# A change to a kernel

A Trainium2 kernel in raw Bass. Each change is traced through the code before it is run; then its result is given, and at the end why.

## The inputs

From the reference program:

~~~python
D_MODEL = 1024
BATCH = 1
SEQ = 512
DEPTH = 2
DEC_BATCH = 8
DEC_SEQ = 16
PAST_LEN = 512
CHUNK = 64
N_EVEN = (DEPTH + 1) // 2
N_ODD = DEPTH // 2
HEAD_DIM = 64
MIX_WIDTH = D_MODEL
FOX_WIDTH = MIX_WIDTH // 2
FOX_HEADS = FOX_WIDTH // HEAD_DIM
RW_WIDTH = MIX_WIDTH - FOX_WIDTH
RW_HEADS = RW_WIDTH // HEAD_DIM
W_LORA = 64
A_LORA = 64
G_LORA = 128
FOX_COLS = 3 * FOX_WIDTH + FOX_HEADS
RW_OFF_W = 3 * RW_WIDTH
RW_OFF_A = RW_OFF_W + W_LORA
RW_OFF_G = RW_OFF_A + A_LORA
RW_COLS = RW_OFF_G + G_LORA
EVEN_IN = FOX_COLS + RW_COLS
Q_BLOCK = 128
GM_CHUNK = 128
GM_GROUPS = 8
GM_WIDTH = D_MODEL
GM_GDIM = GM_WIDTH // GM_GROUPS
D_FF = 2816
FFN_RES_SCALE = 0.5
RMS_EPS = 1e-6
LN_EPS = 1e-5
GN_EPS = 64e-5
kernel_name = 'fox_rwkv7_gmlp_streaming_step'
~~~

The reference program's inputs, by name, type and shape:

~~~text
x_prompt: float32 [1, 512, 1024]
x_sample: float32 [8, 16, 1024]
cache_fox_k: float32 [1, 8, 512, 8, 64]
cache_fox_v: float32 [1, 8, 512, 8, 64]
cache_fox_logf: float32 [1, 8, 512, 8]
state_rwkv: float32 [1, 8, 8, 64, 64]
state_rwkv_shift: float32 [1, 8, 1, 1792]
norm_g: float32 [2, 6, 1024]
ffn_w_in: float32 [2, 2, 1024, 5632]
ffn_w_out: float32 [2, 2, 2816, 1024]
even_w_in: float32 [1, 1024, 3336]
fox_bf: float32 [1, 8]
rw_mu: float32 [1, 1792]
rw_w0: float32 [1, 512]
rw_w2: float32 [1, 64, 512]
rw_a0: float32 [1, 512]
rw_a2: float32 [1, 64, 512]
rw_g2: float32 [1, 128, 512]
rw_kk: float32 [1, 512]
rw_ka: float32 [1, 512]
rw_rk: float32 [1, 8, 64]
rw_ln_g: float32 [1, 512]
rw_ln_b: float32 [1, 512]
even_w_out: float32 [1, 1024, 1024]
gm_w_in: float32 [1, 1024, 2048]
gm_ln_g: float32 [1, 1024]
gm_ln_b: float32 [1, 1024]
gm_w_s: float32 [1, 8, 128, 128]
gm_b_s: float32 [1, 8, 128]
gm_w_out: float32 [1, 1024, 1024]
~~~

## The kernel

This version passes the check below. Parts that the changes do not touch are left out, as marked.

~~~python
import math
from contextlib import ExitStack
import concourse.bass as bass
from concourse import mybir
F32 = mybir.dt.float32
F32R = mybir.dt.float32r
ALU = mybir.AluOpType
ACT = mybir.ActivationFunctionType
AX = mybir.AxisListType.X
P = 128
D = 1024
KD = D // P
SEQ = 512
NSEQ, NEW = 8, 16
TT = SEQ // P + NSEQ * NEW // P
TOK = TT * P
# ... lines 17 to 21 left out
FOXH, HEAD = 8, 64
FOXW = FOXH * HEAD
# ... lines 24 to 29 left out
TURN_BANKS = (6, 0, 6, 4, 6)
TURN_AT = ((0, 7), (1, 5))
RING = TAIL = 7
# ... lines 33 to 40 stand in the diff
        out[name] = slice(at, at + n)
        at += n
    return out, at
ATT_AT, ATT_N = columns(ATT)
# ... lines 45 to 92 left out
def before(stage, what):
    total = 0
    for name, counts in STAGES.items():
        if name == stage:
            return total
        total += counts[what]
    raise KeyError(stage)
def build(nc, io):
    ctx = ExitStack()
    with ctx:
        def sb(name, shape, dt=F32):
            return ctx.enter_context(nc.sbuf_tensor(name, shape, dt))
        def sem(name):
            return ctx.enter_context(nc.semaphore(name))
# ... lines 107 to 116 left out
        norm_buf = sb("norm_buf", [P, 4 * D])
        g_post, g_pre = norm_buf[:, 0:D], norm_buf[:, D:2 * D]
        squares = [norm_buf[:, 2 * D:3 * D], norm_buf[:, 3 * D:4 * D]]
        xn_buf = sb("xn_buf", [P, 2 * D])
        xn = [xn_buf[:, 0:D], xn_buf[:, D:2 * D]]
        stat = sb("stat", [P, 8, TT])
        ident = sb("ident", [P, P])
# ... lines 124 to 134 left out
        with ExitStack() as even:
# ... lines 136 to 139 left out
            logf = eb("logf", [P, TT, FOXH])
            with ExitStack() as fox:
                def fb(name, shape, dt=F32):
                    return fox.enter_context(nc.sbuf_tensor(name, shape, dt))
                qk = fb("qk", [P, 8, TOK])
                vtok = fb("vtok", [P, TT, FOXW])
                att_const = fb("att_const", [P, ATT_N])
                rmax, nmax = fb("rmax", [P, 8]), fb("nmax", [P, 8])
                esum, rsum = fb("esum", [P, 8]), fb("rsum", [P, 8])
                f_raw = fb("f_raw", [P, KD, FOXH])
                f_hi = fb("f_hi", [P, KD, FOXH], F32R)
                f_lo = fb("f_lo", [P, KD, FOXH], F32R)
# ... lines 152 to 161 stand in the diff
                rw_const = wb("rw_const", [P, RWC_N])
                par = wb("par", [P, 34])
                shift = wb("shift", [P, NSEQ * 14])
# ... lines 165 to 175 left out
        with ExitStack() as odd:
            def ob(name, shape):
                return odd.enter_context(nc.sbuf_tensor(name, shape, F32))
            u_cols = ob("u_cols", [P, KD, TOK])
            ws, ws_t = ob("ws", [P, KD, P]), ob("ws_t", [P, KD, P])
            ws_new, ws_new_t = ob("ws_new", [P, KD, P]), ob("ws_new_t", [P, KD, P])
            ln_g, ln_b = ob("ln_g", [P, D]), ob("ln_b", [P, D])
# ... lines 183 to 193 stand in the diff
        c_rows = norm_buf[:, :].rearrange("p (h c) -> p h c", c=SEQ)
# ... lines 195 to 206 stand in the diff
        def level_mask(lv):
            return rwc["levels"][:, (lv - 1) * P:lv * P]
        par_rows, shift_rows = rows_raw[0:34, 0:P], rows_raw[0:NSEQ * 14, P:2 * P]
        t0, t1, t2, t3, t4, t5, t6, t7, t8, t9 = (yflat[:, 512 * i:512 * i + 512] for i in range(10))
        gram = yflat[:, 0:4096].rearrange("p (h c) -> p h c", h=8)
        t_inv = yflat[:, 4096:5120]
# ... lines 213 to 224 left out
        ps = ctx.enter_context(nc.psum_tensor("ps", [P, 8, 512], F32))
        s_x = [sem(f"x{t}_loaded") for t in range(TT)]
# ... lines 227 to 231 left out
        s_pair_read = [sem("gate_read"), sem("up_read")]
# ... lines 233 to 247 left out
        s_xnew = sem("x_updated")
# ... lines 249 to 251 left out
        s_alo = sem("act_lo_written")
        s_store, s_rsp = sem("y_stored"), sem("prompt_state_stored")
# ... lines 254 to 260 stand in the diff
            "scores", "scores_with_bias", "exponentials", "row_sum_inverse", "sum_diagonals"))
        s_pt, s_pta, s_ptd, s_o, s_oh, s_ol = (sem(n) for n in (
            "prob_turned", "prob_t_by_act", "prob_t_by_dve", "fox_out", "fox_hi", "fox_lo"))
        s_rwc, s_par, s_st = sem("rw_loaded"), sem("rw_parameters"), sem("states_loaded")
        s_rwd, s_rwa, s_rwe, s_rwp = (sem(f"rw_{n}_steps") for n in ("dve", "act", "pe", "pool"))
        s_gm, s_ws0, s_wt, s_wt_read = (sem(n) for n in (
            "spatial_loaded", "ws_new_cleared", "spatial_turned", "spatial_read"))
# ... lines 268 to 283 stand in the diff
        def halves(buf, k):
            if isinstance(k, int):
                return buf[:, k, :].rearrange("p (a b) -> p a b", a=2)
            return buf[:, bass.ds(k, 1), :].rearrange("p o (a b) -> p (o a) b", a=2)
# ... lines 288 to 291 left out
        def sp_row(sp, i, base, half_base, src):
            sp.wait_ge(s_row_lo, base + i + 1)
            sp.dma_start(row_raw[i % 2][:, :], src).then_inc(s_row_raw[i % 2], 16)
        def act_split_pair(act, c, n):
            act.wait_ge(s_pair_raw[c], (n + 1) * 16)
            act.wait_ge(s_pair_mm[c], n + 1)
            act.activation(pair_hi[c][:, :, :], pair_raw[c][:, :, :], ACT.Copy).then_inc(s_pair_hi[c], 1)
# ... lines 299 to 304 left out
        def act_split_row(act, i, base, half_base):
            n = ring(base)
            act.wait_ge(s_row_raw[i % 2], (half_base + i // 2 + 1) * 16)
            if base + i >= n:
                act.wait_ge(s_row_mm, base + max(0, i - n + 1))
            act.activation(row_hi[i % n][:, :], row_raw[i % 2][:, :], ACT.Copy).then_inc(s_row_hi, 1)
        def dve_split_row(dve, i, base):
            n = ring(base)
            dve.wait_ge(s_row_hi, base + i + 1)
            dve.tensor_tensor(row_lo[i % n][:, :], row_raw[i % 2][:, :], row_hi[i % n][:, :].bitcast(F32),
                              ALU.subtract).then_inc(s_row_lo, 1)
        def pe_pair(pe, n):
            for c in range(2):
                pe.wait_ge(s_pair_lo[c], n + 2)
                pe.wait_ge(s_pair_read[c], n + 1)
# ... lines 320 to 327 left out
        def pe_first_pair(pe, n, m=None):
            for c in range(2):
                pe.wait_ge(s_pair_lo[c], n + 2)
                pe.wait_ge(s_pair_read[c], n + 1)
# ... lines 332 to 348 left out
        def pe_rows(pe, kt, groups, base, group_base, left_hi, left_lo, left_ready, m=None):
            def products(g, k, t):
                i, bank = g * kt + k, (ODD_BANKS if g % 2 else EVEN_BANKS)[t]
                n = ring(base)
                for w, a in ((row_hi, left_hi), (row_hi, left_lo), (row_lo, left_hi)):
                    mm = pe.matmul(ps[:, bank, :], a[:, k, t * P:(t + 1) * P], w[i % n][:, :],
                                   start=(k == 0 and w is row_hi and a is left_hi),
                                   stop=(k == kt - 1 and w is row_lo))
                if t == TT - 1:
                    mm.then_inc(s_row_mm, 1)
                elif k == kt - 1:
                    mm.then_inc(s_out, 1)
            for g in range(groups):
                by_row = kt - TAIL if m is not None and g == groups - 1 else kt
                for k in range(by_row):
                    pe.wait_ge(s_row_lo, base + g * kt + k + 3)
# ... lines 365 to 372 left out
                if by_row < kt:
                    for t in range(TT):
                        for k in range(by_row, kt):
                            if t == 0:
                                pe.wait_ge(s_row_lo, base + g * kt + k + 3)
# ... lines 378 to 382 left out
        def wait_output(eng, g, t, kt, base, group_base):
            if t < TT - 1:
                eng.wait_ge(s_out, (group_base + g) * (TT - 1) + t + 1)
            else:
                eng.wait_ge(s_row_mm, base + (g + 1) * kt)
        def splits_and_outputs(kt, groups, split, evict, last=True):
# ... lines 389 to 509 left out
        def act_root_ahead(act, m, s):
# ... lines 511 to 520 left out
            act.activation(stat[:, 4, s:s + 1], stat[:, 3, s:s + 1], ACT.Sqrt, bias=eps[:, 0:1],
                           scale=1 / D).then_inc(s_rt[1], 1)
# ... lines 523 to 537 left out
        def act_norm(act, m, scale, groups):
            first = 10 * (m - 1)
            for s in range(TT):
# ... lines 541 to 549 left out
                act.activation(stat[:, 1, s:s + 1], stat[:, 6, s:s + 1], ACT.Sqrt, bias=stat[:, 7, s:s + 1],
                               scale=1 / D / scale ** 2).then_inc(s_rt[0], 1)
# ... lines 552 to 640 left out
        NQ, NQK, NRW = 2, 4, 7
# ... lines 642 to 679 left out
        def act_even_in(act):
# ... lines 681 to 701 left out
            act.activation(f_tmp[:, :, :], logf[:, :, :], ACT.Abs).then_inc(s_fa, 1)
            act.wait_ge(s_fa, 1)
            act.activation(f_tmp[:, :, :], f_tmp[:, :, :], ACT.Exp, scale=-1.0).then_inc(s_fa, 1)
            act.wait_ge(s_fa, 2)
            act.activation(f_tmp[:, :, :], f_tmp[:, :, :], ACT.Ln, bias=1.0).then_inc(s_fa, 1)
        def dve_even_in(dve):
# ... lines 708 to 712 left out
            def tile(n, dst, last, scale=None):
# ... lines 714 to 716 left out
                if scale is None:
                    dve.tensor_copy(dst, wide(2)).then_inc(s_pair_read[1], 1)
                else:
                    dve.tensor_scalar(dst, wide(2), scale, None, ALU.mult).then_inc(s_pair_read[1], 1)
# ... lines 721 to 732 left out
            dve.tensor_copy(f_rows.rearrange("p (a b) -> p a b", a=2), ps[0:FOXH, 6:8, 0:HALF]).then_inc(s_f_read, 1)
# ... lines 734 to 739 left out
            for t in range(TT):
                wait_output(dve, 0, t, KD, r0, g0)
                dve.tensor_copy(vtok[:, t, :], ps[:, EVEN_BANKS[t], :]).then_inc(s_evict, 1)
            dve.wait_ge(s_fa, 3)
            dve.wait_ge(s_z, 1)
            dve.scalar_tensor_tensor(out=logf[:, :, :], in0=logf[:, :, :], scalar=0.0, in1=f_tmp[:, :, :],
                                     op0=ALU.min, op1=ALU.subtract).then_inc(s_logf, 1)
# ... lines 747 to 760 left out
        def dve_even_outputs(dve):
            dve.wait_ge(s_pair_read[0], before("even_in", 0) + NQK + NRW + 1)
            dve.wait_ge(s_pair_read[1], before("even_in", 0) + NQK + NRW + 1)
            dve.tensor_copy(last_cols[:, :, 0:1], rw[:, :, SEQ:SEQ + 1]).then_inc(s_last, 1)
# ... lines 765 to 774 left out
        def sp_even_outputs(sp):
            sp.wait_ge(s_evict, (before("even_in", 2) + 1) * TT + 1)
# ... lines 777 to 784 left out
            sp.wait_ge(s_logf, 1)
            store(sp, io["fl_p"][0, 0].rearrange("(t p) h -> p t h", p=P), logf[:, 0:4, :])
            store(sp, io["fl_s"][0].rearrange("s t h -> (s t) h"), logf[:, 4, :])
        def pe_prompt_c(pe):
            pe.wait_ge(s_att_const, 16)
            pe.wait_ge(s_logf, 1)
            pe.wait_ge(s_kt_read, TT + 2)
            for t in range(4):
                mm = pe.matmul(ps[0:FOXH, 1, t * P:SEQ], logf[:, t, :], tri_ones[:, 0:SEQ - t * P],
                               start=(t == 0), stop=(t == 3))
# ... lines 795 to 801 stand in the diff
        def pe_prompt_rows(pe):
# ... lines 803 to 809 stand in the diff
                act.activation(c_rows[:, h, :], ps[:, h, :], ACT.Copy).then_inc(s_cra, 1)
        PSTEPS = 16
# ... lines 812 to 814 left out
        def act_prompt(act):
            def exponentials(n):
                p, qt, kl, b = pstep(n)
                for h in range(2):
# ... lines 819 to 821 left out
                    act.activation(prob[n % 2][h][:, 0:kl], prob[n % 2][h][:, 0:kl], ACT.Exp,
                                   bias=nmax[:, b + h:b + h + 1], scale=-1.0,
                                   accum_out=esum[:, b + h:b + h + 1]).then_inc(s_ex, 1)
            exponentials(0)
            for n in range(PSTEPS + 1):
# ... lines 827 to 833 left out
                if n < PSTEPS:
# ... lines 835 to 838 left out
                    act.activation(prob_t[0][:, 0:kl], ps[:, 4, 0:kl], ACT.Copy).then_inc(s_pta, 1)
        def dve_prompt(dve):
            def biased(n):
                p, qt, kl, b = pstep(n)
                for h in range(2):
# ... lines 844 to 846 left out
                    dve.tensor_tensor_reduce(out=prob[n % 2][h][:, 0:kl], in0=ps[:, b + h, 0:kl],
                                             in1=c_rows[:, 2 * p + h, 0:kl], scale=1.0, scalar=3e38,
                                             op0=ALU.add, op1=ALU.min,
                                             accum_out=nmax[:, b + h:b + h + 1]).then_inc(s_bs, 1)
            def diagonals(n):
                b = pstep(n)[3]
                dve.wait_ge(s_ex, 2 * n + 2)
                dve.reciprocal(rsum[:, b:b + 2], esum[:, b:b + 2]).then_inc(s_rs, 1)
# ... lines 855 to 863 left out
            for n in range(PSTEPS + 1):
                if n + 1 < PSTEPS:
                    biased(n + 1)
                if n >= 1:
# ... lines 868 to 870 left out
                    dve.tensor_tensor(act_lo[:, p, cols], ps[:, 6 + (n - 1) % 2, 0:P],
                                      act_hi[:, p, cols].bitcast(F32), ALU.subtract).then_inc(s_ol, 1)
# ... lines 873 to 880 left out
        def pe_prompt(pe):
            def scores(n):
                p, qt, kl, b = pstep(n)
                if n >= 2:
                    pe.wait_ge(s_bs, 2 * n - 2)
                for h in range(2):
                    rows = slice(64 * h, 64 * h + 64)
                    pe.matmul(ps[:, b + h, 0:kl], qk[rows, p, qt * P:(qt + 1) * P], qk[rows, 4 + p, 0:kl],
                              start=True, stop=False)
                for h in range(2):
                    pe.matmul(ps[:, b + h, qt * P:kl], ident[:, :], causal, start=False, stop=True)\
                      .then_inc(s_sc, 1)
            def turn(n):
                p, qt, kl, b = pstep(n)
                pe.wait_ge(s_dg, n + 1)
                for h in range(2):
                    if n:
                        pe.wait_ge(s_ptd if h else s_pta, n)
                    for k in range(qt + 1):
                        mm = pe.matmul(ps[:, 4 + h, k * P:(k + 1) * P], prob[n % 2][h][:, k * P:(k + 1) * P],
                                       sum_diag[n % 2][:, h, :], start=True, stop=True)
                    mm.then_inc(s_pt, 1)
            def outputs(n):
                p, qt, kl, b = pstep(n)
                pe.wait_ge(s_pta, n + 1)
                pe.wait_ge(s_ptd, n + 1)
                if n >= 2:
                    pe.wait_ge(s_ol, n - 1)
                for k in range(qt + 1):
                    for h in range(2):
                        mm = pe.matmul(ps[64 * h:64 * h + 64, 6 + n % 2, 0:P],
                                       vtok[:, k, p * P + 64 * h:p * P + 64 * h + 64],
                                       prob_t[h][:, k * P:(k + 1) * P], start=(k == 0), stop=(k == qt))
                mm.then_inc(s_o, 1)
            pe.wait_ge(s_cra, FOXH // 2)
            pe.wait_ge(s_crd, FOXH // 2)
            scores(0)
            for n in range(PSTEPS + 1):
                if n + 1 < PSTEPS:
                    scores(n + 1)
                if n >= 1:
# ... lines 922 to 1098 stand in the diff
            return v.rearrange("p (k o) -> p k o", o=1).broadcast_to([P, n, c])
        def same(v, n):
            return v.rearrange("p (o c) -> p o c", o=1).broadcast_to([P, n, v.shape[-1]])
# ... lines 1102 to 1114 left out
        def stepper(eng, signal, steps, kind):
            names = steps["streams" if kind == "streams" else "prompt"]
            at = [0]
            def to(place):
                if kind == "ahead" and place > at[0]:
                    eng.wait_ge(signal, at[0] + 1)
                    eng.sem_inc(signal, place - at[0])
                    at[0] = place
            def step(ins, name):
                assert names[at[0]] == name, (names[at[0]], name)
                ins.then_inc(signal, 1)
                at[0] += 1
            return step, lambda name: to(names.index(name)), lambda: to(len(names))
# ... lines 1128 to 1133 stand in the diff
                src = io[name][0]
                if name == "rw_rk":
                    src = src.rearrange("h d -> (h d)")
# ... lines 1137 to 1156 left out
            for h in range(2):
                store(sp, io["rs_s"][0].rearrange("s (p h) v k -> h v (s p) k", h=2)[h],
# ... lines 1159 to 1165 stand in the diff
            act.wait_ge(s_par, 1)
            act.activation(par[:, :], ps[:, 0, 0:34], ACT.Copy)
            act.activation(shift[:, :], ps[:, 0, 128:240], ACT.Copy).then_inc(s_par, 1)
# ... lines 1169 to 1220 left out
        def dve_decay_ahead(dve, N, step, streams):
            D, A, E, L = N
# ... lines 1223 to 1305 left out
        def dve_rwkv_tile(dve, tile, streams, to_streams):
            D, A, E, L = tile_counts(tile, streams)
# ... lines 1308 to 1334 left out
            last = levels(streams)[-1]
# ... lines 1336 to 1343 left out
            if streams:
                for h in range(2):
                    rows = slice(64 * h, 64 * h + 64)
# ... lines 1347 to 1382 left out
            if streams:
                for h in range(8):
                    rows = slice(64 * (h % 2), 64 * (h % 2) + 64)
# ... lines 1386 to 1393 left out
        def act_rwkv_tile(act, tile, streams, to_streams):
            D, A, E, L = tile_counts(tile, streams)
# ... lines 1396 to 1422 left out
            else:
                for c in range(2):
                    act.wait_ge(s_rwe, E(f"r{c}"))
                    rows = slice(64 * c, P)
                    step(act.activation(r1[rows, :], ps[rows, 0, :], ACT.Copy), f"r{c}")
                    act.wait_ge(s_rwe, E(f"u{c}"))
                    rows = slice(64 * c, 64 * c + 64)
# ... lines 1430 to 1433 left out
                for h in range(2):
                    rows = slice(64 * h, 64 * h + 64)
# ... lines 1436 to 1459 left out
        def pool_rwkv_tile(pool, tile, streams, to_streams):
            D, A, E, L = tile_counts(tile, streams)
# ... lines 1462 to 1477 left out
        def pe_rwkv_tile(pe, tile, streams, to_streams):
            D, A, E, L = tile_counts(tile, streams)
# ... lines 1480 to 1495 left out
            for h in range(8):
                rows = slice(64 * (h % 2), 64 * (h % 2) + 64)
# ... lines 1498 to 1512 left out
            last = levels(streams)[-1]
# ... lines 1514 to 1582 left out
            else:
                for c in range(2):
# ... lines 1585 to 1601 left out
                    rows = slice(64 * c, 64 * c + 64)
# ... lines 1603 to 1637 left out
        def sp_mixer_out(sp, stage, w, load_next, first=0, last=OUT_N * KD):
# ... lines 1639 to 1717 left out
        def act_gmlp(act):
# ... lines 1719 to 1748 left out
            for t in range(TT):
                act.wait_ge(s_gated, t + 1)
                act.activation(act_hi[:, :, t * P:(t + 1) * P], gated[t % 2], ACT.Copy).then_inc(s_ghi, 1)
# ... lines 1752 to 1805 left out
        def _(sp):
# ... lines 1807 to 1833 left out
            for t in range(TT):
                sp.wait_ge(s_xnew, 5 * (NORMS - 1) + t + 1)
# ... lines 1836 to 1841 left out
        def _(pool):
            pool.memset(ident[:, :], 0.0).then_inc(s_const, 1)
# ... lines 1844 to 1847 left out
            pool.memset(eps[:, 1:2], 0.0).then_inc(s_const, 1)
            pool.wait_ge(s_const, 3)
# ... lines 1850 to 1862 stand in the diff
            for m in (2, 3, 4):
                pool_norm(pool, m)
            pool.wait_ge(s_xnew, 5 * 4)
            pool.memset(ws_new[:, :, :], 0.0).then_inc(s_ws0, 1)
            pool_norm(pool, 5)
            pool_norm(pool, 6)
        @block.scalar
# ... lines 1870 to 1877 stand in the diff
            act_even_in(act)
            act_prompt_rows(act)
# ... lines 1880 to 1897 left out
        def _(dve):
            dve.sem_inc(s_rwd, 1)
            dve.sem_inc(s_pair_lo[0], 1)
            dve.sem_inc(s_pair_lo[1], 1)
            dve.sem_inc(s_pair_read[1], 1)
# ... lines 1903 to 1910 stand in the diff
            dve_even_outputs(dve)
            dve_prompt_c(dve)
# ... lines 1913 to 1924 left out
        @block.tensor
        def _(pe):
# ... lines 1927 to 1934 stand in the diff
            pe_ffn(pe, 0, 0, 1)
            pe_even_in(pe)
# ... lines 1937 to 1954 left out
OUTS = {"y_prompt": (1, SEQ, D), "y_sample": (NSEQ, NEW, D), "fk_p": (1, 1, SEQ, FOXH, HEAD),
# ... lines 1956 to 1958 left out
        "gv_s": (1, NSEQ, NEW, D)}
def att_constants():
    import numpy as np
    s, t = np.arange(P)[:, None], np.arange(P)[None, :]
    c = np.zeros((P, ATT_N), np.float32)
# ... lines 1964 to 1973 stand in the diff
    s, t = np.arange(P)[:, None], np.arange(P)[None, :]
    c = np.zeros((P, RWC_N), np.float32)
    for name, chunk in (("tril_p", 64), ("tril_s", NEW)):
        block = s // chunk == t // chunk
        c[:, RWC_AT[name]] = np.concatenate([block & (s < t), block & (s <= t)], 1)
# ... lines 1979 to 1998 left out
    arrays, io = {}, {}
    for name, a in given.items():
        arrays[f"in_{name}_dram"] = a
        io[name] = nc.dram_tensor(f"in_{name}_dram", a.shape, _mybir.dt.from_np(a.dtype), kind="ExternalInput").ap()
    for i, (name, shape) in enumerate(OUTS.items()):
        io[name] = nc.dram_tensor(f"out_{i}_dram", shape, _mybir.dt.float32, kind="ExternalOutput").ap()
# ... lines 2005 to 2007 left out
~~~

## The check

Each version is built for the chip and then run in the instruction-level simulator with its race detector on. The run must end, and the outputs must be finite and agree with the reference within bounds. A version can fail by a data race, a semaphore race, a deadlock, NaN or inf, wrong values, a read of memory that it has not written, or a refusal by the build. The simulator fills memory that was never written with NaN and refuses most reads of bytes that still belong to an earlier tile.

## Change 1, to the kernel above

~~~diff
--- before.py
+++ after.py
@@ -33,8 +33,7 @@
 FFN = (FF_CHUNKS * FF_K, FF_CHUNKS * OUT_N * FF_K, FF_CHUNKS * OUT_N)
 STAGES = {"ffn0": FFN, "even_in": (11, KD, 1), "even_out": (0, OUT_N * KD, OUT_N), "ffn1": FFN, "ffn2": FFN,
           "gm_in": (KD // 2, OUT_N * KD, OUT_N), "gm_out": (0, OUT_N * KD, OUT_N), "ffn3": FFN, "end": (0, 0, 0)}
-ATT = {"tri_ones": 512, "tri_streams": P, "causal": P, "sel8": FOXH, "minus_ones": P,
-       "minus_heads": P}
+ATT = {"tri_ones": 512, "tri_streams": P, "causal": P}
 def columns(table):
     at, out = 0, {}
     for name, n in table.items():
@@ -152,10 +151,13 @@
                 f_tmp = fb("f_tmp", [P, TT, FOXH])
                 bf_all = fb("bf_all", [P, FOXH])
                 pair_cols = fb("pair_cols", [P, 8, P])
-                qk_new = head_rows = pair_cols
-                f_cache = [fb(f"f_cache{i}", [P, 4, FOXH]) for i in range(2)]
-                q_rows = fb("q_rows", [P, 656])
-                c8 = fb("c8", [FOXH, SEQ])
+                head_rows = pair_cols
+                q_blocks = pair_cols[:, :, :].rearrange("p b (k c) -> p b k c", k=4)
+                logf_all = fb("logf_all", [P, NSEQ * FOXH])
+                f_all = fb("f_all", [P, 4, NSEQ * FOXH])
+                sel_all = fb("sel_all", [NSEQ * FOXH, NSEQ, P])
+                c8_buf = fb("c8", [P, SEQ])
+                c8, k_new = c8_buf[0:FOXH, :], c8_buf[:, :].rearrange("p (k c) -> p k c", k=4)
             with ExitStack() as wkv:
                 def wb(name, shape, dt=F32):
                     return wkv.enter_context(nc.sbuf_tensor(name, shape, dt))
@@ -183,11 +185,9 @@
             bs, bs_new = ob("bs", [1, KD, P]), ob("bs_new", [1, KD, P])
             ln_stat = ob("ln_stat", [P, 6, TT])
         gated = [xn[i].rearrange("p (g t) -> p g t", t=P) for i in range(2)]
-        f_rows = q_rows[0:FOXH, 0:TOK]
+        f_rows = xn_buf[0:FOXH, 0:TOK]
         att = {n: att_const[:, ATT_AT[n]] for n in ATT}
-        tri_ones, tri_streams, causal, sel8 = (att[n] for n in ("tri_ones", "tri_streams", "causal", "sel8"))
-        sel8 = sel8[0:FOXH]
-        minus_ones, minus_heads = att["minus_ones"], att["minus_heads"][0:FOXH]
+        tri_ones, tri_streams, causal = (att[n] for n in ("tri_ones", "tri_streams", "causal"))
         yflat = y[:, :, :].rearrange("p t d -> p (t d)")
         ktok = yflat[:, 0:TT * FOXW].rearrange("p (t c) -> p t c", c=FOXW)
         last_rows = yflat[0:9, 2560:2560 + 14 * P]
@@ -195,12 +195,12 @@
         prob = [[xn_buf[:, 1024 * i + 512 * h:1024 * i + 512 * h + 512] for h in range(2)] for i in range(2)]
         prob_t = [pair_raw[h][:, 0:4, :].rearrange("p k c -> p (k c)") for h in range(2)]
         sum_diag = [pair_raw[0][:, 4 + 2 * i:6 + 2 * i, :] for i in range(2)]
-        v_cache = [yflat[:, 2048 * i:2048 * i + 2048].rearrange("p (a c) -> p a c", c=FOXW) for i in range(2)]
-        k_cache = [norm_buf[:, 2048 * i:2048 * i + 2048].rearrange("p (a c) -> p a c", c=FOXW) for i in range(2)]
         new_mask = yflat[:, 4096:5120].rearrange("p (b c) -> p b c", c=P)
+        k_cache, v_cache = ([buf[:, 2048 * i:2048 * i + 2048].rearrange("p (a c) -> p a c", c=FOXW)
+                             for buf in (yflat, norm_buf)] for i in range(2))
         kt_cache = [pair_raw[i][:, :, :].rearrange("p (a k) c -> p a (k c)", a=2) for i in range(2)]
         prob2, prob_t2 = xn_buf[:, 0:TOK], xn_buf[:, TOK:2 * TOK]
-        c_stream = xn_buf[0:FOXH, 2 * TOK:3 * TOK]
+        c_all, out2 = xn_buf[0:NSEQ * FOXH, 2 * TOK:3 * TOK], xn_buf[:, 3 * TOK:3 * TOK + P]
         rwc = {n: rw_const[:, RWC_AT[n]] for n in RWC}
         tril_p, tril_s, two_heads, reset_p, reset_s, stream_rows = (rwc[n] for n in (
             "tril_p", "tril_s", "two_heads", "reset_p", "reset_s", "stream_rows"))
@@ -254,7 +254,7 @@
         s_f_raw, s_f_hi, s_f_split, s_f_mm = (sem(n) for n in ("f_raw_loaded", "f_hi_written", "f_split", "f_products"))
         s_att_const, s_z, s_fa, s_logf = (sem(n) for n in ("att_const_loaded", "f_logits", "f_functions", "logf_done"))
         s_rw0, s_last, s_kt, s_kt_read = (sem(n) for n in ("rw_zeroed", "last_cols_copied", "k_turned", "k_read"))
-        s_c, s_c8, s_qrow0 = sem("c_summed"), sem("c8_copied"), sem("q_rows_cleared")
+        s_c, s_c8 = sem("c_summed"), sem("c8_copied")
         s_hr0, s_hr = sem("head_rows_cleared"), sem("head_rows_set")
         s_cr, s_cra, s_crd = sem("c_rows"), sem("c_rows_by_act"), sem("c_rows_by_dve")
         s_sc, s_bs, s_ex, s_rs, s_dg = (sem(n) for n in (
@@ -268,16 +268,16 @@
         s_mean, s_vsq, s_vroot, s_vinv, s_vgain, s_v, s_new_v = (sem(n) for n in (
             "v_mean", "v_squares", "v_root", "v_inverse", "v_times_gain", "v_normalised", "new_v_stored"))
         s_spatial, s_gated, s_ghi, s_glo = (sem(n) for n in ("spatial_products", "gated", "gated_hi", "gated_lo"))
-        s_qkn, s_f_read = sem("qk_new_copied"), sem("f_rows_copied")
+        s_f_read, s_fall, s_call, s_callr = (sem(n) for n in (
+            "f_rows_copied", "f_all_loaded", "c_all_summed", "c_all_read"))
+        s_sel0, s_sel, s_qb0, s_qkn = (sem(n) for n in ("sel_all_cleared", "sel_all_set", "q_blocks_cleared", "qk_new_set"))
         s_kc = [sem(f"k_cache{i}_loaded") for i in range(2)]
         s_vc = [sem(f"v_cache{i}_loaded") for i in range(2)]
-        s_fc = [sem(f"f_cache{i}_loaded") for i in range(2)]
-        s_mx2, s_rs2 = sem("row_max2"), sem("row_sum_inverse2")
-        s_tk, s_c2, s_kta, s_ktd, s_cs, s_q2 = (sem(n) for n in (
-            "cache_turned", "c2_summed", "kt01_read", "kt23_read", "c2_read", "q_rows_set"))
-        s_sc2, s_nm2, s_ex2, s_pm2, s_pt2, s_ptr2, s_o2, s_oh2, s_ol2 = (sem(n + "2") for n in (
-            "scores", "minus_max", "exponentials", "probabilities", "prob_turned", "prob_t_read", "fox_out", "fox_hi",
-            "fox_lo"))
+        s_tk, s_kta, s_ktd = (sem(n) for n in ("cache_turned", "kt01_read", "kt23_read"))
+        s_sc2, s_mn2, s_ex2, s_rs2, s_pt2, s_ptr2 = (sem(n + "2") for n in (
+            "scores", "minimum", "exponentials", "row_sum_inverse", "prob_turned", "prob_t_read"))
+        s_o2, s_on2, s_ot2, s_oh2, s_ol2 = (sem(n + "2") for n in (
+            "products", "products_scaled", "products_turned", "fox_hi", "fox_lo"))
         block = ctx.enter_context(nc.Block())
         def wide(b):
             return ps[:, b:b + 2, 0:HALF]
@@ -795,7 +795,7 @@
             mm.then_inc(s_c, 1)
         def dve_prompt_c(dve):
             dve.wait_ge(s_c, 1)
-            dve.tensor_copy(c8[:, :], ps[0:FOXH, 1, :]).then_inc(s_c8, 1)
+            dve.tensor_copy(c8, ps[0:FOXH, 1, :]).then_inc(s_c8, 1)
             for h in range(1, FOXH, 2):
                 dve.wait_ge(s_cr, h + 1)
                 dve.tensor_copy(c_rows[:, h, :], ps[:, h, :]).then_inc(s_crd, 1)
@@ -803,7 +803,7 @@
             pe.wait_ge(s_hr, 1)
             pe.wait_ge(s_c8, 1)
             for h in range(FOXH):
-                pe.matmul(ps[:, h, :], head_rows[0:FOXH, h, :], c8[:, :], start=True, stop=True).then_inc(s_cr, 1)
+                pe.matmul(ps[:, h, :], head_rows[0:FOXH, h, :], c8, start=True, stop=True).then_inc(s_cr, 1)
         def act_prompt_rows(act):
             for h in range(0, FOXH, 2):
                 act.wait_ge(s_cr, h + 1)
@@ -922,177 +922,210 @@
                     outputs(n - 1)
                 if n < PSTEPS:
                     turn(n)
-        def after(n, lag=0):
-            return n + (3 - lag)
         flat = ps[:, :, :].rearrange("p b c -> p (b c)")
         def sp_streams(sp):
+            for b in range(NSEQ):
+                sp.dma_start(f_all[:, :, FOXH * b:FOXH * b + FOXH],
+                             io["cache_fox_logf"][0, b].rearrange("(t p) h -> p t h", p=P)).then_inc(s_fall, 16)
             sp.wait_ge(s_store, sum(stores))
-            sp.wait_ge(s_ol, PSTEPS)
             sp.dma_start(new_mask, io["new_mask"].rearrange("p (b c) -> p b c", c=P)).then_inc(s_att_const, 16)
-            with sp.Fori(0, NSEQ // 2) as i:
-                for slot in range(2):
-                    b = 2 * i + slot
-                    one = lambda a: a[0, bass.ds(b, 1)]
-                    sp.wait_ge(s_tk, after(b, 2))
-                    sp.dma_start(k_cache[slot][:, :, :],
-                                 one(io["cache_fox_k"]).rearrange("o (t p) h d -> p (o t) (h d)", p=P))\
-                      .then_inc(s_kc[slot], 16)
-                    sp.wait_ge(s_c2, after(b, 2))
-                    sp.dma_start(f_cache[slot][:, :, :],
-                                 one(io["cache_fox_logf"]).rearrange("o (t p) h -> p (o t) h", p=P))\
-                      .then_inc(s_fc[slot], 16)
-                    sp.wait_ge(s_o2, after(b, 2))
-                    sp.dma_start(v_cache[slot][:, :, :],
-                                 one(io["cache_fox_v"]).rearrange("o (t p) h d -> p (o t) (h d)", p=P))\
-                      .then_inc(s_vc[slot], 16)
+            for b in range(NSEQ):
+                slot = b % 2
+                if b == 1:
+                    sp.wait_ge(s_ol, PSTEPS)
+                if b >= 2:
+                    sp.wait_ge(s_tk, 2 * (b - 1))
+                sp.dma_start(k_cache[slot], io["cache_fox_k"][0, b].rearrange("(t p) h d -> p t (h d)", p=P))\
+                  .then_inc(s_kc[slot], 16)
+                if b >= 2:
+                    sp.wait_ge(s_o2, b - 1)
+                sp.dma_start(v_cache[slot], io["cache_fox_v"][0, b].rearrange("(t p) h d -> p t (h d)", p=P))\
+                  .then_inc(s_vc[slot], 16)
         def pe_streams(pe):
-            def keys(i, slot):
-                b = 2 * i + slot
-                pe.wait_ge(s_kc[slot], 16 * i + 16)
-                pe.wait_ge(s_kta, after(b, 1))
-                pe.wait_ge(s_ktd, after(b, 1))
-                for p in (1, 2, 3, 0):
-                    if p == 0:
-                        pe.wait_ge(s_ol2, after(b, 2))
+            def keys(b):
+                pe.wait_ge(s_kc[b % 2], 16 * (b // 2 + 1))
+                if b:
+                    pe.wait_ge(s_kta, b)
+                    pe.wait_ge(s_ktd, b)
+                for p in range(4):
+                    if p == 2 and b >= 2:
+                        turn_out(b - 2)
+                    if p == 3 and b >= 2:
+                        pe.wait_ge(s_on2, b - 1)
                     for k in range(4):
-                        mm = pe.transpose(ps[:, p, k * P:(k + 1) * P], k_cache[slot][:, k, p * P:(p + 1) * P],
+                        mm = pe.transpose(ps[:, p, k * P:(k + 1) * P], k_cache[b % 2][:, k, p * P:(p + 1) * P],
                                           ident[:, :])
-                mm.then_inc(s_tk, 1)
-                pe.wait_ge(s_fc[slot], 16 * i + 16)
-                pe.wait_ge(s_ptr2, after(b, 2))
+                    if p % 2:
+                        mm.then_inc(s_tk, 1)
+            def forgets():
+                pe.wait_ge(s_fall, 16 * NSEQ)
+                rows = slice(0, NSEQ * FOXH)
                 for k in range(4):
-                    pe.matmul(ps[0:FOXH, 6, k * P:SEQ], f_cache[slot][:, k, :], tri_ones[:, 0:SEQ - k * P],
+                    pe.matmul(ps[rows, 6, k * P:SEQ], f_all[:, k, :], tri_ones[:, 0:SEQ - k * P],
                               start=(k == 0), stop=(k == 3))
                 for k in range(4):
-                    pe.matmul(ps[0:FOXH, 7, 0:P], f_cache[slot][:, k, :], tri_ones[:, P:2 * P],
-                              start=(k == 0), stop=False)
-                pe.matmul(ps[0:FOXH, 7, 0:P], logf[:, 4, :], tri_streams, start=False, stop=True)\
-                  .then_inc(s_c2, 1)
+                    pe.matmul(ps[rows, 7, 0:P], f_all[:, k, :], tri_ones[:, P:2 * P], start=(k == 0), stop=False)
+                pe.matmul(ps[rows, 7, 0:P], logf_all[:, :], tri_streams, start=False, stop=True)\
+                  .then_inc(s_call, 1)
             def scores(b):
-                pe.wait_ge(s_kta, after(b))
-                pe.wait_ge(s_ktd, after(b))
-                pe.wait_ge(s_q2, after(b))
-                pe.wait_ge(s_ex2, after(b, 1))
+                pe.wait_ge(s_kta, b + 1)
+                pe.wait_ge(s_ktd, b + 1)
                 for p in range(4):
-                    pe.matmul(ps[:, 4, :], q_rows[:, p * P:(p + 1) * P], kt_cache[p // 2][:, p % 2, :], start=(p == 0), stop=False)
-                pe.matmul(ps[:, 4, :], minus_heads, c_stream[0:FOXH, 0:SEQ], start=False, stop=True)
+                    pe.matmul(ps[32 * p:32 * p + 32, 4, :], q_blocks[:, b, p, :], kt_cache[p // 2][:, p % 2, :],
+                              start=True, stop=False, skip_group_check=True)
                 for p in range(4):
-                    pe.matmul(ps[:, 5, 0:P], q_rows[:, p * P:(p + 1) * P], qk_new[:, 4 + p, :],
-                              start=(p == 0), stop=False)
-                pe.matmul(ps[:, 5, 0:P], minus_heads, c_stream[0:FOXH, SEQ:TOK], start=False, stop=False)
-                pe.matmul(ps[:, 5, 0:P], ident[:, :], new_mask[:, bass.ds(b, 1), :].rearrange("p o c -> p (o c)"),
-                          start=False, stop=True).then_inc(s_sc2, 1)
-            def turn(b, last=False):
-                pe.wait_ge(s_pm2, after(b))
-                pe.wait_ge(s_cs, after(b, 0 if last else -1))
+                    pe.matmul(ps[32 * p:32 * p + 32, 5, 0:P], q_blocks[:, b, p, :], k_new[:, p, :],
+                              start=True, stop=False, skip_group_check=True)
+                pe.matmul(ps[:, 4, :], sel_all[:, b, :], c_all[:, 0:SEQ], start=False, stop=True, skip_group_check=True)
+                pe.matmul(ps[:, 5, 0:P], sel_all[:, b, :], c_all[:, SEQ:TOK], start=False, stop=False,
+                          skip_group_check=True)
+                pe.matmul(ps[:, 5, 0:P], ident[:, :], new_mask[:, b, :], start=False, stop=True,
+                          skip_group_check=True).then_inc(s_sc2, 1)
+            def turn(b):
+                pe.wait_ge(s_ex2, b + 1)
+                if b:
+                    pe.wait_ge(s_ptr2, b)
+                    pe.wait_ge(s_ol2, b)
                 for k in range(5):
                     mm = pe.transpose(flat[:, 6 * 512 + k * P:6 * 512 + (k + 1) * P], prob2[:, k * P:(k + 1) * P],
                                       ident[:, :])
                 mm.then_inc(s_pt2, 1)
-            def products(i, slot):
-                b = 2 * i + slot
-                pe.wait_ge(s_ptr2, after(b))
-                pe.wait_ge(s_vc[slot], 16 * i + 16)
-                pe.wait_ge(s_ol2, after(b, 1))
-                for p in range(4):
-                    for k in range(5):
-                        v = v_cache[slot][:, k, p * P:(p + 1) * P] if k < 4 else vtok[:, 4, p * P:(p + 1) * P]
-                        mm = pe.matmul(ps[:, 0, p * 32:p * 32 + 32], v, prob_t2[:, k * P + p * 32:k * P + p * 32 + 32],
-                                       start=(k == 0), stop=(k == 4))
+            def products(b):
+                pe.wait_ge(s_ptr2, b + 1)
+                pe.wait_ge(s_vc[b % 2], 16 * (b // 2 + 1))
+                for k in range(5):
+                    for p in range(4):
+                        v = v_cache[b % 2][:, k, p * P:(p + 1) * P] if k < 4 else vtok[:, 4, p * P:(p + 1) * P]
+                        mm = pe.matmul(ps[32 * p:32 * p + 32, 3, 0:P], prob_t2[:, k * P + p * 32:k * P + p * 32 + 32],
+                                       v, start=(k == 0), stop=(k == 4), skip_group_check=True)
                 mm.then_inc(s_o2, 1)
+            def turn_out(b):
+                pe.wait_ge(s_on2, b + 1)
+                pe.transpose(ps[:, 7, P:2 * P], out2, ident[:, :]).then_inc(s_ot2, 1)
             pe.wait_ge(s_ol, PSTEPS)
             pe.wait_ge(s_att_const, 32)
-            keys(0, 0)
+            pe.wait_ge(s_sel, 1)
+            pe.wait_ge(s_qkn, 1)
+            keys(0)
+            forgets()
+            pe.wait_ge(s_callr, 1)
             scores(0)
-            def step(i, slot):
-                keys(i + slot, 1 - slot)
-                turn(2 * i + slot)
-                scores(2 * i + slot + 1)
-                products(i, slot)
-            with pe.Fori(0, NSEQ // 2 - 1) as i:
-                step(i, 0)
-                step(i, 1)
-            step(NSEQ // 2 - 1, 0)
-            turn(NSEQ - 1, True)
-            products(NSEQ // 2 - 1, 1)
+            for b in range(NSEQ):
+                if b + 1 < NSEQ:
+                    keys(b + 1)
+                else:
+                    turn_out(b - 1)
+                turn(b)
+                if b + 1 < NSEQ:
+                    scores(b + 1)
+                products(b)
+            turn_out(NSEQ - 1)
         def diagonal(buf, h, b):
-            return buf[64 * h:64 * h + 64, 0:4, bass.ds(SEQ + NEW * b, NEW)]
+            return buf[64 * h:64 * h + 64, 0:4, SEQ + NEW * b:SEQ + NEW * b + NEW]
         def products(h):
-            return ps[64 * h:64 * h + 64, 0, 0:P].rearrange("p (a c) -> p a c", c=32)[:, :, NEW * h:NEW * h + NEW]
+            return ps[64 * h:64 * h + 64, 7, P:2 * P].rearrange("p (a c) -> p a c", c=32)[:, :, NEW * h:NEW * h + NEW]
         def act_streams(act):
             def keys(b):
-                act.wait_ge(s_sc2, after(b, 1))
-                act.wait_ge(s_tk, after(b))
+                act.wait_ge(s_tk, 2 * b + 1)
+                if b:
+                    act.wait_ge(s_sc2, b)
                 act.activation(kt_cache[0], ps[:, 0:2, :], ACT.Copy).then_inc(s_kta, 1)
-                act.wait_ge(s_c2, after(b))
-                act.activation(c_stream[0:FOXH, :], flat[0:FOXH, 6 * 512:6 * 512 + TOK], ACT.Copy).then_inc(s_cs, 1)
-                for h in range(2):
-                    rows = slice(64 * h, 64 * h + 64)
-                    ins = act.activation(
-                        q_rows[rows, NEW * h:NEW * h + 640].rearrange("p (a c) -> p a c", c=160)[:, :, 0:NEW],
-                        qk_new[rows, 0:4, bass.ds(NEW * b, NEW)], ACT.Copy, scale=-1.0)
-                ins.then_inc(s_q2, 1)
             def soft(b):
-                act.wait_ge(s_nm2, after(b))
-                act.wait_ge(s_pt2, after(b, 1))
-                act.activation(prob2[:, :], flat[:, 4 * 512:4 * 512 + TOK], ACT.Exp, bias=nmax[:, 0:1],
+                act.wait_ge(s_mn2, b + 1)
+                if b:
+                    act.wait_ge(s_pt2, b)
+                act.activation(prob2[:, :], flat[:, 4 * 512:4 * 512 + TOK], ACT.Exp, bias=nmax[:, 0:1], scale=-1.0,
                                accum_out=esum[:, 0:1]).then_inc(s_ex2, 1)
             def turned(b):
-                act.wait_ge(s_pt2, after(b))
-                act.wait_ge(s_o2, after(b, 1))
+                act.wait_ge(s_pt2, b + 1)
+                if b:
+                    act.wait_ge(s_o2, b)
                 act.activation(prob_t2[:, :], flat[:, 6 * 512:6 * 512 + TOK], ACT.Copy).then_inc(s_ptr2, 1)
             def outputs(b):
-                act.wait_ge(s_o2, after(b))
+                act.wait_ge(s_ot2, b + 1)
                 act.activation(diagonal(act_hi, 0, b), products(0), ACT.Copy)
                 act.activation(diagonal(act_hi, 1, b), products(1), ACT.Copy).then_inc(s_oh2, 1)
-            act.wait_ge(s_qrow0, 1)
-            act.wait_ge(s_ol, PSTEPS)
-            act.activation(qk_new[:, :, :], qk[:, :, SEQ:TOK], ACT.Copy).then_inc(s_qkn, 1)
-            act.wait_ge(s_qkn, 1)
             keys(0)
+            act.wait_ge(s_call, 1)
+            act.activation(c_all, flat[0:NSEQ * FOXH, 6 * 512:6 * 512 + TOK], ACT.Copy).then_inc(s_callr, 1)
             soft(0)
-            with act.Fori(0, NSEQ - 1) as b:
-                keys(b + 1)
+            for b in range(NSEQ):
+                if b:
+                    outputs(b - 1)
+                if b + 1 < NSEQ:
+                    keys(b + 1)
                 turned(b)
-                soft(b + 1)
-                outputs(b)
-            turned(NSEQ - 1)
+                if b + 1 < NSEQ:
+                    soft(b + 1)
             outputs(NSEQ - 1)
         def dve_streams(dve):
             def keys(b):
-                dve.wait_ge(s_sc2, after(b, 1))
-                dve.wait_ge(s_tk, after(b))
+                dve.wait_ge(s_tk, 2 * b + 2)
+                if b:
+                    dve.wait_ge(s_sc2, b)
                 dve.tensor_copy(kt_cache[1], ps[:, 2:4, :]).then_inc(s_ktd, 1)
             def soft(b):
-                dve.wait_ge(s_sc2, after(b))
-                dve.tensor_reduce(rmax[:, 0:1], flat[:, 4 * 512:4 * 512 + TOK], AX, ALU.max).then_inc(s_mx2, 1)
-                dve.wait_ge(s_mx2, b + 1)
-                dve.tensor_scalar(nmax[:, 0:1], rmax[:, 0:1], -1.0, None, ALU.mult).then_inc(s_nm2, 1)
+                dve.wait_ge(s_sc2, b + 1)
+                if b:
+                    dve.wait_ge(s_ex2, b)
+                dve.tensor_reduce(nmax[:, 0:1], flat[:, 4 * 512:4 * 512 + TOK], AX, ALU.min).then_inc(s_mn2, 1)
+            def scaled(b):
+                dve.wait_ge(s_rs2, b + 1)
+                dve.wait_ge(s_o2, b + 1)
+                if b:
+                    dve.wait_ge(s_ot2, b)
+                dve.tensor_scalar(out2, ps[:, 3, 0:P], rsum[:, 0:1], None, ALU.mult).then_inc(s_on2, 1)
             def total(b):
-                dve.wait_ge(s_ex2, after(b))
-                dve.wait_ge(s_pm2, after(b, 1))
+                dve.wait_ge(s_ex2, b + 1)
+                if b:
+                    dve.wait_ge(s_on2, b)
                 dve.reciprocal(rsum[:, 0:1], esum[:, 0:1]).then_inc(s_rs2, 1)
             def outputs(b):
-                dve.wait_ge(s_oh2, after(b))
+                dve.wait_ge(s_oh2, b + 1)
                 for h in range(2):
                     ins = dve.tensor_tensor(diagonal(act_lo, h, b), products(h), diagonal(act_hi, h, b).bitcast(F32),
                                             ALU.subtract)
                 ins.then_inc(s_ol2, 1)
-            dve.memset(q_rows[:, :], 0.0).then_inc(s_qrow0, 1)
             keys(0)
             soft(0)
             total(0)
-            with dve.Fori(0, NSEQ - 1) as b:
-                keys(b + 1)
-                soft(b + 1)
-                total(b + 1)
-                outputs(b)
+            for b in range(NSEQ):
+                if b:
+                    outputs(b - 1)
+                if b + 1 < NSEQ:
+                    keys(b + 1)
+                    soft(b + 1)
+                scaled(b)
+                if b + 1 < NSEQ:
+                    total(b + 1)
             outputs(NSEQ - 1)
+        def pool_fox_setup(pool):
+            pool.wait_ge(s_xnew, 5)
+            pool.memset(head_rows[0:FOXH, :, :], 0.0).then_inc(s_hr0, 1)
+            pool.memset(sel_all[:, :, :], 0.0).then_inc(s_sel0, 1)
+            pool.wait_ge(s_hr0, 1)
+            pool.affine_select(out=head_rows[0:FOXH, :, :], in_=head_rows[0:FOXH, :, :], compare_op=ALU.not_equal,
+                               fill=1.0, base=0, pattern=[[-1, FOXH], [0, P]], channel_multiplier=1).then_inc(s_hr, 1)
+            pool.wait_ge(s_sel0, 1)
+            sel = sel_all[:, :, :].rearrange("p b (h q) -> p b h q", q=NEW)
+            pool.affine_select(out=sel, in_=sel, compare_op=ALU.not_equal, fill=1.0, base=0,
+                               pattern=[[-FOXH, NSEQ], [-1, FOXH], [0, NEW]], channel_multiplier=1).then_inc(s_sel, 1)
         def pool_streams(pool):
-            with pool.Fori(0, NSEQ) as b:
-                pool.wait_ge(s_rs2, b + 1)
-                pool.tensor_tensor(prob2[:, :], prob2[:, :], rsum[:, 0:1].broadcast_to([P, TOK]), ALU.mult)\
-                    .then_inc(s_pm2, 1)
+            for c in range(2):
+                pool.wait_ge(s_pair_read[c], before("even_in", 0) + NQK + NRW + 1)
+            pool.wait_ge(s_cr, FOXH)
+            pool.memset(q_blocks, 0.0).then_inc(s_qb0, 1)
+            pool.wait_ge(s_qb0, 1)
+            for h in range(2):
+                rows = slice(64 * h, 64 * h + 64)
+                for p in range(4):
+                    pool.tensor_copy(q_blocks[rows, :, p, NEW * h:NEW * h + NEW],
+                                     qk[rows, p, SEQ:TOK].rearrange("p (b q) -> p b q", q=NEW)).then_inc(s_qb0, 1)
+            pool.wait_ge(s_qb0, 9)
+            pool.wait_ge(s_logf, 1)
+            pool.tensor_copy(logf_all[:, :].rearrange("p (b h) -> p b h", b=NSEQ),
+                             logf[:, 4:5, :].broadcast_to([P, NSEQ, FOXH]))
+            pool.tensor_copy(k_new, qk[:, 4:8, SEQ:TOK]).then_inc(s_qkn, 1)
         F4 = lambda a: a.rearrange("p (k c) -> p k c", k=4)
         H8 = lambda a: a.rearrange("p (h c) -> p h c", h=8)
         def stretch(v, n, c):
@@ -1128,6 +1161,7 @@
         DECAY = 0.5 * math.exp(-0.5)
         def sp_rwkv(sp):
             sp.wait_ge(s_qkn, 1)
+            sp.wait_ge(s_ol, PSTEPS)
             sp.dma_start(rw_const[:, :], io["rw_const"]).then_inc(s_rwc, 16)
             sp.dma_start(par_rows[0:14, :], io["rw_mu"][0].rearrange("(i c) -> i c", c=P)).then_inc(s_rwc, 16)
             for n, name in enumerate(("rw_kk", "rw_ka", "rw_rk", "rw_ln_g", "rw_ln_b")):
@@ -1159,7 +1193,7 @@
                       state_raw[64 * h:64 * h + 64, :, 64 * h:64 * h + 64])
         def pe_rwkv_setup(pe):
             pe.wait_ge(s_rwc, 16 * 13)
-            pe.wait_ge(s_ol2, NSEQ + 2)
+            pe.wait_ge(s_ol2, NSEQ)
             pe.transpose(ps[:, 0, 0:34], par_rows[0:34, :], ident[0:34, 0:34])
             pe.transpose(ps[:, 0, 128:240], shift_rows[:, :], ident[0:112, 0:112]).then_inc(s_par, 1)
         def act_rwkv_setup(act):
@@ -1850,13 +1884,8 @@
             pool.affine_select(out=ident[:, :], in_=ident[:, :], compare_op=ALU.not_equal, fill=1.0,
                                base=0, pattern=[[-1, P]], channel_multiplier=1).then_inc(s_const, 1)
             pool.sem_inc(s_rwp, 1)
-            pool.sem_inc(s_pm2, 2)
             pool_norm(pool, 1)
-            pool.wait_ge(s_xnew, 5)
-            pool.memset(head_rows[0:FOXH, :, :], 0.0).then_inc(s_hr0, 1)
-            pool.wait_ge(s_hr0, 1)
-            pool.affine_select(out=head_rows[0:FOXH, :, :], in_=head_rows[0:FOXH, :, :], compare_op=ALU.not_equal,
-                               fill=1.0, base=0, pattern=[[-1, FOXH], [0, P]], channel_multiplier=1).then_inc(s_hr, 1)
+            pool_fox_setup(pool)
             pool_streams(pool)
             pool_rwkv_first(pool)
             rwkv(pool, pool_rwkv_tile)
@@ -1870,8 +1899,6 @@
         def _(act):
             act.sem_inc(s_pair_read[0], 1)
             act.sem_inc(s_rwa, 1)
-            for s in (s_kta, s_cs, s_q2, s_ex2, s_ptr2, s_oh2):
-                act.sem_inc(s, 2)
             act_first_norm(act)
             act_ffn(act, 0, 1)
             act_norm(act, 1, 0.5, 4)
@@ -1903,8 +1930,6 @@
             dve.sem_inc(s_hid_lo, 1)
             dve.sem_inc(s_row_lo, 2)
             dve.sem_inc(s_evict, 1)
-            for s in (s_ktd, s_nm2, s_ol2):
-                dve.sem_inc(s, 2)
             dve_first_norm(dve)
             dve_norm(dve, 1, 0.5, dve_ffn(dve, 0))
             dve_even_in(dve)
@@ -1927,8 +1952,6 @@
             pe.sem_inc(s_rwe, 1)
             pe.sem_inc(s_pair_mm[0], 1)
             pe.sem_inc(s_pair_mm[1], 1)
-            for s in (s_tk, s_c2, s_sc2, s_pt2, s_o2):
-                pe.sem_inc(s, 2)
             pe.wait_ge(s_const, 4)
             for t in range(3):
                 pe_turn(pe, 0, t)
@@ -1964,10 +1987,7 @@
     c[:, ATT_AT["tri_ones"]] = np.concatenate([s <= t, np.ones((P, 512 - P), bool)], 1)
     c[:, ATT_AT["tri_streams"]] = (s // NEW == t // NEW) & (s <= t)
     c[:, ATT_AT["causal"]] = np.where(t <= s, 0, 1e30)
-    c[0:FOXH, ATT_AT["sel8"]] = np.eye(FOXH)
-    c[:, ATT_AT["minus_ones"]] = -1
-    c[0:FOXH, ATT_AT["minus_heads"]] = np.where(np.arange(FOXH)[:, None] == t // NEW, -1, 0)
-    new = [np.where((t // NEW == b) & (t % NEW <= s % NEW), 0, -1e30) for b in range(NSEQ)]
+    new = [np.where((t // NEW == b) & (t % NEW <= s % NEW), 0, 1e30) for b in range(NSEQ)]
     return c, np.concatenate(new, 1).astype(np.float32)
 def rw_constants():
     import numpy as np
~~~

### Trace

1. Hunks.
- `ATT` loses `sel8`, `minus_ones`, `minus_heads`; the `new_mask` fill becomes +1e30.
- New SBUF: `logf_all` [128,64], `f_all` [128,4,64], `sel_all` [64,8,128], `c8_buf` [128,512]. `q_blocks` aliases `head_rows`; `k_new` aliases `c8`.
- `f_rows` moves to `xn_buf[0:8, 0:640]`; `c_all` and `out2` lie in `xn_buf` columns 1280:1920 and 1920:2048.
- `k_cache` and `v_cache` are rebuilt over `yflat` and `norm_buf`.
- New semaphores `s_fall`, `s_call`, `s_callr`, `s_sel0`, `s_sel`, `s_qb0`, `s_mn2`, `s_on2`, `s_ot2`; the pre-increments of 2 go.
- The stream functions on all five engines are unrolled and rewritten: banks 0-3 keys, 3 products, 4-5 scores, 6-7 turns.
- `sp_rwkv` gains `s_ol`; `pe_rwkv_setup` waits `s_ol2 >= 8`.

2. Cache layout. The outer generator runs over `i`, so `k_cache` = [`yflat[0:2048]`, `norm_buf[0:2048]`] and `v_cache` = [`yflat[2048:4096]`, `norm_buf[2048:4096]`]. Does a load overwrite live data? Slot 0 covers `ktok` and part of `last_rows`; it follows `sp.wait_ge(s_store, sum(stores))`. Slot 1 covers `c_rows`, last read by `biased(15)` on DVE, and `sp.wait_ge(s_ol, PSTEPS)` at b = 1 precedes it. Reuse at b = 2 waits `s_tk >= 2`, which is the last transpose of `keys(0)`, and `s_o2 >= 1`; at b = 7 it waits 12 and 6. Both match stream b-2. `new_mask` at 4096:5120 is disjoint from the caches.

3. `s_fall`: eight DMAs share it and the only wait is `16 * NSEQ` = 128, the full count. `s_att_const >= 32` is also full. The wait for 16 in `pe_prompt_c` could be met by the `new_mask` DMA only if unordered; that wait and that DMA both predate the change, and the lines that define `stores` are left out.

4. `q_blocks`. Does `pool.memset(q_blocks, 0.0)` hit `head_rows` while PE reads it? `pool.wait_ge(s_cr, FOXH)` counts all eight `pe_prompt_rows` matmuls, and the same wait frees `c8` for `k_new`. The eight copies follow `s_qb0 >= 1` and write disjoint blocks; `s_qb0 >= 9` collects them before `s_qkn`. The `qk` writers are covered by the `s_pair_read` waits, with the expression `dve_even_outputs` uses; the ACT increments are left out.

5. `logf_all`. Its copy carries no increment; the next Pool instruction, the `k_new` copy, increments `s_qkn`, and PE waits `s_qkn >= 1` before `forgets`. The Trainium skill, GPSIMD Engine Reference, states a strict per-core order only through each core serving its own partitions, with completion joined over all eight cores. Both copies span 128 partitions, each core finishes its share of the first before starting the second, and neither reads another core's write. It is the thinnest ordering in the change.

6. Order on PE: K0, F, S0; then for b: K(b+1) containing `turn_out(b-1)` at p = 2, T(b), S(b+1), P(b); at b = 7 `turn_out(6)`, T7, P7, `turn_out(7)`. ACT: k0, `c_all`, soft0, then out(b-1), k(b+1), turned(b), soft(b+1). DVE: k0, soft0, total0, then out(b-1), k(b+1), soft(b+1), scaled(b), total(b+1).

7. Deadlock? b = 0: K1 needs `s_kta`, `s_ktd >= 1`, given after `s_tk` 1 and 2. T0 needs `s_ex2 >= 1` from soft0. S1 needs k1 on both engines (`s_tk` 3, 4; `s_sc2 >= 1`). P0 needs turned(0), which precedes soft(1) on ACT. DVE soft(1) needs S1, scaled(0) needs P0. b = 1: K2 at p = 2 needs `s_on2 >= 1`, available. ACT out(0) needs `s_ot2 >= 1`; DVE out(0) follows; k2 on DVE needs `s_tk >= 6`. T1 needs `s_ol2 >= 1`, met. b = 7: `turn_out(6)` needs `s_on2 >= 7`, from scaled(6) after P6; T7 needs `s_ol2 >= 7`; `turn_out(7)` needs `s_on2 >= 8`. No cycle forms, and `s_ol2` ends at 8, equal to the new wait.

8. Banks 0-3. ACT copies banks 0:2 after p = 1 while PE writes banks 2 and 3: different banks. Bank 3 is shared with products. P(b) writes it after DVE k(b+1) read it, since S(b+1) waited `s_ktd >= b+2`; P7 follows S7, `s_ktd >= 8`. K(b) overwrites bank 3 after `s_on2 >= b-1`, scaled(b-2), whose P(b-2) is the last product before it. DVE k(b+1) against P(b) is ordered as above.

9. Banks 4-5. `pe.wait_ge(s_ex2, ...)` left `scores`; T(b), directly before S(b+1), waits `s_ex2 >= b+1`, so the exponential has read them. DVE's min precedes that exponential via `s_mn2`; the next min follows `s_sc2`. For flags, the Trainium skill, PSUM — Partial Sum Buffer, gives the zero region as bank × written quadrants, so four `start=True` matmuls on partitions 0, 32, 64, 96 do not clear one another, and the 128-partition additions accumulate. These are column tiles, which may share a bank. The `sel_all` matmul has 64 rows from partition 0; the same page warns of different row tiles within one tiling mode, and both such matmuls use row tile 0.

10. Banks 6-7. F follows `s_ol >= 16`. T0 follows `s_callr`. `turn_out(b-1)` writes bank 7 columns 128:256: was turned(b-1) done reading 0:128? P(b-1) waited `s_ptr2 >= b` earlier on PE. T(b) waits `s_ol2 >= b`, so both engines have left bank 7, and DVE reads after ACT through `s_oh2`. `turn_out(7)` follows T7's `s_ol2 >= 7` and P7's `s_ptr2 >= 8`.

11. Small SBUF. `out2` is rewritten after `s_ot2 >= b`. `rsum`: scaled waits `s_rs2`, total waits `s_on2`. `esum`: soft(b+1) on ACT must follow total(b); `s_mn2 >= b+2` comes from DVE soft(b+1), after total(b) in DVE's FIFO. `nmax` is guarded by `s_ex2 >= b`. `prob2` is guarded by `s_pt2`, `prob_t2` by `s_o2`, `kt_cache` by `s_sc2`. The first writes into `pair_raw` and `xn_buf` follow PE's `s_ol` wait through `s_tk` and `s_call`. `f_rows` in `xn_buf`: its readers and the last `xn` readers are left out.

12. Values. The old code negated q and c under a max, giving exp(-(qk + c) + mask). The new code forms x = qk + c + mask(+1e30) and computes exp(-x + min x), the same quantity and the prompt path's form. Score row 32p+16h+q is head 2p+h; `sel_all` fills where partition − 8b − h = 0, picking row 8b+h of `c_all`. For new columns, `logf_all` repeats per stream and `tri_streams` sums inside each; foreign columns are masked to weight 0. Products [row, 128 dims] are scaled per row and transposed to [dim, row], matching `products(h)`. All 128 columns of banks 3 and 5 are written before reads.

13. Space and removals. Added bytes per partition: 256 + 1024 + 4096; removed: 2624 + 256 + 1056. Net growth is 1440 bytes; the total cannot be formed. Pool touches only SBUF. The removed Pool scaling took `s_pm2` along, replaced by `s_ex2` in `turn`. `rw_const` formerly sat behind `s_ol` through `s_qkn`; the new wait restores that, and how far it overlaps fox buffers is not printed.

14. Weighing. No fault follows from the printed lines. The riskiest new access is `turn_out` into bank 7, closed by `pe.wait_ge(s_ptr2, b + 1)` in products and `pe.wait_ge(s_ol2, b)` in turn. Possible residues, in order met: `f_rows` in `xn_buf`, the unsignalled `logf_all` copy, `rw_const` over buffers still in use. The forecast is a pass.

Verdict before the run: it passes the check (chance of passing: 66 in 100).

### Result

The version passed the check. It also gave the right result on a Trainium2 chip.

## Why change 1 passed

A near version failed with a data race:

~~~text
PsumBankConflict: PSUM bank conflict (core 0): Activation READ(ps) and the earlier PE WRITE(ps) both use PSUM bank 7, partitions 0-31, and nothing orders them: the earlier instruction is PE instruction #4461 and engine Activation is only synchronized with PE instructions through #4448.
Prior Instruction I-8205 :  PE Matmult out=[dt.float32@ps_set+3584:[[4096, 128], [1, 128]]] in=[dt.float32@ident_set:[[128, 128], [1, 128]], dt.float32@xn_buf_set+512:[[2048, 128], [1, 128]]] start_tensor_calc=True stop_tensor_calc=True is_transpose=True tile_size=(128, 128) tile_position=(0, 0)  update:S[prob_turned2]++1
[cut]
~~~

From that version to this one:

~~~diff
--- before.py
+++ after.py
@@ -986,6 +986,5 @@
                 if b:
                     pe.wait_ge(s_ptr2, b)
-                if b >= 2:
-                    pe.wait_ge(s_ol2, b - 1)
+                    pe.wait_ge(s_ol2, b)
                 for k in range(5):
                     mm = pe.transpose(flat[:, 6 * 512 + k * P:6 * 512 + (k + 1) * P], prob2[:, k * P:(k + 1) * P],
~~~

The tightest place is PSUM bank 7, which now has two tenants. `turn(b)` transposes five blocks from `flat` column `6 * 512`; the fifth (k = 4) lands in bank 7, columns 0:128. `turn_out` writes `ps[:, 7, P:2 * P]`, which ACT and then DVE read in `outputs`.

On PE, `turn_out(b - 1)` is issued before `turn(b)` (inside `keys(b + 1)` at p = 2; at b = 7 directly before `turn(7)`). With the near version's `pe.wait_ge(s_ol2, b - 1)`, `turn(b)` waits only for `outputs(b - 2)` (at b = 1, where `if b >= 2` skips the wait, for no outputs at all), while ACT's `outputs(b - 1)` waits only for `s_ot2`. The message fits: the PE instruction is the transpose that updates `prob_turned2`, at `ps_set+3584` = 7 × 512, and ACT is synchronized only through #4448, short of #4461. The ACT read is cut off, but of the printed ACT reads of bank 7 only `products(0)` in `outputs(b - 1)` touches partitions 0-31 without being ordered against that write: the `c_all` copy is ordered by `s_callr` and `turned` by `s_pt2` and `s_ptr2`.

The columns are disjoint, but the Trainium skill, PSUM — Partial Sum Buffer, states that two engines in one bank × quadrant collide even at different addresses; the message agrees. `pe.wait_ge(s_ol2, b)` closes it: DVE's `outputs(b - 1)` increments `s_ol2` after `s_oh2`, so both readers have left the bank. The near version on a chip: not run.

The trace in hindsight. Step 10 decided it: "T(b) waits `s_ol2 >= b`, so both engines have left bank 7", the line the near version weakened. Step 14 named bank 7 and that wait. Steps 3, 4, 11 and 13 rested partly on left-out lines (`stores`, the ACT `s_pair_read` increments, the readers of `f_rows`, the size of `rw_const`). Step 5 rested on per-core order for the unsignalled `logf_all` copy. The pass settles these doubts for the checker, and the space total for the build; the correct chip result agrees with them but does not prove the ordering on every schedule.

To carry over. When a change puts two results in different columns of one PSUM bank, check each PE write to that bank against every ACT and DVE read of either result, by bank and not by column. Recount the wait index against the latest result PE has already issued there, not the one before it.
